# A change to a kernel

A Trainium2 kernel in Tile. Each change is traced through the code before it is run; then its result is given, and at the end why.

## The inputs

From the reference program:

~~~python
D_MODEL = 2048
BATCH = 1
SEQ = 256
DEPTH = 1
BLK = 128
EPS = 1e-6
NEG = -1e30
TINY = 1e-30
FORCE = 1e4
A_DILATIONS = (1, 4, 16)
A_WINDOWS = (128, 512, 2048)
A_GROUPS = 3
A_HEADS = 4
A_HD = 128
B_HEADS = 16
B_KV = 2
B_REP = B_HEADS // B_KV
B_HD = 64
CMP_LEN = 32
CMP_STRIDE = 16
CMP_HIDDEN = 128
SLC_LEN = 64
N_SEL = 16
WIN = 512
N_BRANCH = 2
X_HEADS = 4
X_HD = 128
N_MEM = 256
PEER_HEADS = 8
PEER_DK = 256
N_KEYS = 128
N_EXPERTS = N_KEYS * N_KEYS
PEER_TOPK = 16
PEER_V_SCALE = 0.25
A_QKV_COLS = 3 * A_GROUPS * A_HEADS * A_HD
B_Q_COLS = B_HEADS * B_HD
B_KV_COLS = 3 * 2 * B_KV * B_HD
B_GATE_COLS = B_HEADS * 3
MERGE_COLS = N_BRANCH * D_MODEL
IN_COLS = A_QKV_COLS + B_Q_COLS + B_KV_COLS + B_GATE_COLS + MERGE_COLS
SPLITS = [A_QKV_COLS, A_QKV_COLS + B_Q_COLS, A_QKV_COLS + B_Q_COLS + B_KV_COLS, A_QKV_COLS + B_Q_COLS + B_KV_COLS + B_GATE_COLS]
kernel_name = 'hybrid_dilated_nsa_peer_block'
_drawn_inputs = setup_inputs
def setup_inputs(seed: int = 0) -> dict:
    key = jax.random.key(seed)
    ks = jax.random.split(key, 25)
    L, D = DEPTH, D_MODEL
    def nrm(k, shape, scale):
        return jax.random.normal(k, shape, jnp.float32) * scale
    def gain(k, shape):
        return 1.0 + 0.01 * jax.random.normal(k, shape, jnp.float32)
    return {
        'x': nrm(ks[0], (BATCH, SEQ, D), 1.0),
        'mem': nrm(ks[1], (BATCH, N_MEM, D), 1.0),
        'norm_mix': gain(ks[2], (L, D)),
        'w_in': nrm(ks[3], (L, D, IN_COLS), D ** -0.5),
        'w_cmp_k1': nrm(ks[4], (L, CMP_LEN * B_HD, CMP_HIDDEN), (CMP_LEN * B_HD) ** -0.5),
        'w_cmp_k2': nrm(ks[5], (L, CMP_HIDDEN, B_HD), CMP_HIDDEN ** -0.5),
        'pe_cmp_k': nrm(ks[6], (L, CMP_LEN, B_HD), 0.1),
        'w_cmp_v1': nrm(ks[7], (L, CMP_LEN * B_HD, CMP_HIDDEN), (CMP_LEN * B_HD) ** -0.5),
        'w_cmp_v2': nrm(ks[8], (L, CMP_HIDDEN, B_HD), CMP_HIDDEN ** -0.5),
        'pe_cmp_v': nrm(ks[9], (L, CMP_LEN, B_HD), 0.1),
        'w_up_a': nrm(ks[10], (L, A_HEADS * A_HD, D), (A_HEADS * A_HD) ** -0.5),
        'w_up_b': nrm(ks[11], (L, B_HEADS * B_HD, D), (B_HEADS * B_HD) ** -0.5),
        'w_out': nrm(ks[12], (L, D, D), D ** -0.5),
        'norm_x': gain(ks[13], (L, D)),
        'norm_mem': gain(ks[14], (L, D)),
        'w_xq': nrm(ks[15], (L, D, X_HEADS * X_HD), D ** -0.5),
        'w_xkv': nrm(ks[16], (L, D, 2 * X_HEADS * X_HD), D ** -0.5),
        'w_xo': nrm(ks[17], (L, X_HEADS * X_HD, D), (X_HEADS * X_HD) ** -0.5),
        'norm_ffn': gain(ks[18], (L, D)),
        'w_pq': nrm(ks[19], (L, D, PEER_HEADS * PEER_DK), D ** -0.5),
        'sub_keys1': nrm(ks[20], (L, N_KEYS, PEER_DK // 2), (PEER_DK // 2) ** -0.5),
        'sub_keys2': nrm(ks[21], (L, N_KEYS, PEER_DK // 2), (PEER_DK // 2) ** -0.5),
        'expert_u': nrm(ks[22], (L, N_EXPERTS, D), D ** -0.5),
        'expert_v': nrm(ks[23], (L, N_EXPERTS, D), PEER_V_SCALE),
        'norm_final': gain(ks[24], (D,)),
    }
def setup_inputs(seed=0):
    import zlib
    import numpy as np
    out = dict(_drawn_inputs(seed))
    spreads = {}
    factors = {'norm_mix': 5.828,
     'pe_cmp_k': 8.0,
     'norm_x': 8.0,
     'norm_mem': 8.0,
     'norm_ffn': 34.336,
     'norm_final': 32.179}
    for name, (base, spread) in spreads.items():
        noise = np.random.default_rng([zlib.crc32(name.encode()), seed]).standard_normal(out[name].shape)
        drawn = base * np.exp(spread * noise) if base else spread * noise
        out[name] = __import__('jax').numpy.asarray(drawn.astype(out[name].dtype))
    for name, factor in factors.items():
        out[name] = (out[name] * factor).astype(out[name].dtype)
    return out
~~~

## The kernel

This version passes the check below. Parts that the changes do not touch are left out, as marked.

~~~python
from contextlib import ExitStack, contextmanager
import numpy as np
import concourse.bacc as _bacc
import concourse.bass as bass
import concourse.tile as tile
from concourse import mybir
from concourse.bass_utils import run_bass_kernel_spmd
F32 = mybir.dt.float32
R = mybir.dt.float32r
U32 = mybir.dt.uint32
AF = mybir.ActivationFunctionType
ALU = mybir.AluOpType
AX = mybir.AxisListType
PSUM = bass.MemoryType.PSUM
D = 2048
T = 256
KT = D // 128
EPS = 1e-6
NEG = -1e30
TINY = 1e-30
DIL = (1, 4, 16)
XSCALE = 128.0 ** -0.5
BSCALE = 0.125
# ... lines 24 to 34 stand in the diff
class Banks:
    def __init__(self, pool, tags):
        self.pool, self.tags, self.n = pool, tags, 0
    def tile(self, shape, dt, name):
        self.n += 1
        return self.pool.tile(shape, dt, name=name, tag=self.tags[(self.n - 1) % len(self.tags)])
def drain(gen):
    for _ in gen:
        pass
def setup(tc, I, out):
    c = Ctx()
    c.tc, c.nc, c.I, c.out = tc, tc.nc, I, out
    nc = c.nc
    c.guards = []
    def pool(name, bufs=1, space=None, side=None):
        kw = {}
        if space is not None:
            kw["space"] = space
        if side is not None:
            kw["side"] = side
        g = tc.tile_pool(name=name, bufs=bufs, **kw)
# ... lines 56 to 58 left out
    c.g_raw, c.rawp = pool("raw", 3)
    c.g_hl, c.hlp = pool("hl", 4)
    c.g_rp, c.rp = pool("rp")
    c.g_pp, c.pp = pool("ps", 1, PSUM)
    c.pj = Banks(c.pp, ["b0", "b1", "b2", "b3"])
    c.rfree = [f"rp{i}" for i in range(8)]
    c.bg = []
    c.n_tick, c.rate = 0, 1
    c.ident = c.cp.tile([128, 128], F32, name="ident")
    nc.gpsimd.dma_start(c.ident[:], I["cst"][:, 0:128])
    c.gains = c.cp.tile([128, 4, KT], F32, name="gains")
    nc.scalar.dma_start(c.gains[:], I["gains"])
    c.iota = c.cp.tile([128, 128], F32, name="iota")
    nc.gpsimd.dma_start(c.iota[:], I["cst"][:, 128:256])
# ... lines 73 to 75 left out
def rpage(c, shape, name):
    tag = c.rfree.pop(0)
    t = c.rp.tile(shape, R, name=name, tag=tag)
    return t, tag
def tick(c):
    c.n_tick += c.rate
    if c.n_tick < 1:
        return
    c.n_tick -= 1
    for g in list(c.bg):
        try:
            with c.tc.issue_after(c.last_sub):
                next(g)
            return
        except StopIteration:
            c.bg.remove(g)
def pipeline(items):
    depth = max(len(i) for i in items)
    for t in range(len(items) + depth - 1):
        for s in reversed(range(depth)):
            i = t - s
            if 0 <= i < len(items) and s < len(items[i]):
                items[i][s]()
        yield
def finish_bg(c):
    while c.bg:
        drain(c.bg.pop(0))
def split_unit(c, src, cols=512, raw=None, hl=None):
    nc = c.nc
    if raw is None:
        raw = c.rawp.tile([128, 2, 512], F32, name="raw", tag="raw")
    nc.sync.dma_start(raw[:, :, :cols], src)
    res = []
    for k in range(2):
# ... lines 110 to 114 left out
        nc.scalar.copy(h[:, :cols], raw[:, k, :cols])
        c.last_sub = nc.vector.tensor_sub(l[:, :cols], raw[:, k, :cols], h[:, :cols].bitcast(F32)).ins
        res.append((h, l))
    return res
def proj_tok(c, unit, nk, X, evac, cols=512):
    nc = c.nc
    ps = [c.pj.tile([128, 512], F32, name="pj") for _ in range(2)]
    for u in range(nk // 2):
        parts = split_unit(c, unit(u), cols)
        for k in range(2):
            kt = 2 * u + k
            h, l = parts[k]
            xh, xl = X(kt)
            for hf in range(2):
                s = slice(hf * 128, hf * 128 + 128)
# ... lines 130 to 133 left out
        tick(c)
    for hf in range(2):
        evac(hf, ps[hf])
def first_x(c, X):
    c.xz = c.cp.tile([128, 512], R, name="xz")
    c.nc.scalar.copy(c.xz[:, 0:256], X(0)[0].bitcast(F32))
    c.nc.scalar.activation(c.xz[:, 256:512], c.ident[:, 0:1].to_broadcast([128, 256]), AF.Copy, scale=0.0)
def proj_col(c, unit, nk, X, evac, step, pre=None):
    nc = c.nc
    ps = [c.pj.tile([128, 2, 256], F32, name="pj") for _ in range(2)]
    for u in range(nk // 2):
        if pre is not None:
            pre(u)
        parts = split_unit(c, unit(u))
        for k in range(2):
            kt = 2 * u + k
            h, l = parts[k]
            xh, xl = X(kt)
            for j in range(4):
                s = slice(j * 128, j * 128 + 128)
# ... lines 154 to 164 left out
def sumsq(c, ss, hf, nb, x, tmp):
    nc = c.nc
    if hf == 0:
        nc.scalar.activation(tmp[:, 0, :], x, AF.Square, accum_out=ss[:, hf, nb:nb + 1])
    else:
        nc.vector.scalar_tensor_tensor(tmp[:, 1, :], x, 1.0, x, ALU.mult, ALU.mult,
                                       accum_out=ss[:, hf, nb:nb + 1])
def rstd_of(c, ss, name):
    nc = c.nc
    ms = c.cp.tile([128, 2], F32, name=name + "_ms", tag="ms", bufs=2)
    rs = c.cp.tile([128, 2], F32, name=name + "_rs", tag="rs", bufs=2)
    nc.vector.reduce_sum(ms[:], ss[:], axis=AX.X)
    nc.vector.tensor_scalar(ms[:], ms[:], 1.0 / D, EPS, ALU.mult, ALU.add)
    nc.gpsimd.tensor_tensor(rs[:], ms[:], c.mhalf[:], op=ALU.pow)
    return rs
def rstd_row(c, rs, psp, pstag, name):
    nc = c.nc
    ps = psp.tile([128, 512], F32, name=pstag)
    for hf in range(2):
        nc.tensor.matmul(ps[:, hf * 128:hf * 128 + 128], rs[:, hf:hf + 1].to_broadcast([128, 128]), c.ident[:],
                         start=True, stop=True)
    row = c.cp.tile([128, 256], F32, name=name, tag="rsrow", bufs=2)
    nc.scalar.copy(row[:], ps[:, 0:256])
    return row
@contextmanager
def tc_after(c, insts):
    with ExitStack() as st:
        for i in insts:
            st.enter_context(c.tc.issue_after(i))
        yield
def new_ss(c, name):
    return c.cp.tile([128, 2, 4], F32, name=name, tag="ss", bufs=2)
def gain_T(c, src, dst, gi, nb, psp, pstag, qs=(0, 1)):
    nc = c.nc
    for q in qs:
        ps = psp.tile([128, 2, 256], F32, name=pstag)
        for k in range(2):
            o = (q * 2 + k) * 128
            for hf in range(2):
                nc.tensor.transpose(ps[:, k, hf * 128:hf * 128 + 128], src(hf)[:, o:o + 128], c.ident[:])
# ... lines 205 to 214 left out
def phase1(c):
    nc, I, pool = c.nc, c.I, c.pool
    c.g_p1, p1 = pool("p1")
    c.g_pr, pr = pool("pr", side="right")
    free = [(p1, f"pg{i}") for i in range(21)] + [(pr, f"pr{i}") for i in range(8)]
    def page(shape, name, dt=F32):
        p, tag = free.pop(0)
        return p.tile(shape, dt, name=name, tag=tag), (p, tag)
    scp, trp, pvp = Banks(c.pp, ["s0", "s1"]), Banks(c.pp, ["tr"]), Banks(c.pp, ["pv"])
    cst = I["cst"]
    tmp, tmp_s = page([128, 2, 512], "sqtmp")
    xs = [page([128, 2, 512], f"x{nb}") for nb in range(4)]
    for nb in range(4):
        for hf in range(2):
# ... lines 229 to 231 left out
    N = lambda kt: (nT[kt // 4][0][0][:, kt % 4, :], nT[kt // 4][1][0][:, kt % 4, :])
    xsrc = lambda hf, nb: xs[nb][0][:, hf, :]
    ss = new_ss(c, "ss0")
    for nb in range(4):
        last = gain_T(c, lambda hf, nb=nb: xsrc(hf, nb), N, 0, nb, c.pj, "pj")
    with tc_after(c, last):
        for nb in range(4):
# ... lines 239 to 243 left out
    tk = lambda: tick(c)
# ... lines 245 to 248 left out
    free.extend(s for _, s in xs)
# ... lines 250 to 270 left out
        for _ in range(6):
            yield
        for nb in range(4):
# ... lines 274 to 281 left out
        for nb in range(4):
# ... lines 283 to 300 left out
    free.extend(s for _, s in mem)
    attA, attB = pool("att", 2, side="right")
    ya = [page([128, 4, 256], "yah", R), page([128, 4, 256], "yal", R)]
    def item_a(hf, h, sh):
# ... lines 305 to 309 left out
        def scores():
            banks = [scp.tile([128, 2, 256], F32, name="sc") for _ in range(2)]
            sc = [banks[g // 2][:, g % 2, :nk] for g in range(3)]
            for g in range(3):
                nc.tensor.matmul(sc[g], aq[g][0][:, h, q0:q0 + 128], ak[g][0][:, h, 0:nk],
                                 start=True, stop=True)
            S = v["S"] = attB.tile([128, 4, 256], F32, name="S")
            st = v["st"] = attB.tile([128, 8], F32, name="st", bufs=4)
            for g in range(3):
                nc.vector.scalar_tensor_tensor(S[:, g, :nk], dmask[:, g, c0:], -A_SLOPES[g * 4 + h] / XSCALE,
                                               sc[g], ALU.mult, ALU.add)
            nc.vector.reduce_max(st[:, 0:1], S[:, 0:3, :nk], axis=AX.XY)
            nc.vector.tensor_scalar_mul(st[:, 1:2], st[:, 0:1], -XSCALE)
# ... lines 323 to 327 left out
        def flip():
            PT = v["PT"] = attB.tile([128, 8, 128], F32, name="PT")
            for i0 in range(0, len(pairs), 4):
                grp = pairs[i0:i0 + 4]
                tr = trp.tile([128, 4, 128], F32, name="tr")
# ... lines 333 to 335 left out
        def values():
            if h == 0:
                sh["pv"] = pvp.tile([128, 4, 128], F32, name="pv")
                sh["O"] = attB.tile([128, 4, 128], F32, name="O", bufs=1)
            pv = sh["pv"]
# ... lines 341 to 344 left out
        def out_t():
            tr = trp.tile([128, 4, 128], F32, name="tr")
# ... lines 347 to 352 left out
        for hf in range(2):
# ... lines 354 to 356 left out
        free.extend(s for _, s in aq + ak + av)
        yield
    c.bg.append(attn_a())
    c.rate = 0.5
# ... lines 361 to 376 left out
    def compress():
# ... lines 378 to 387 left out
        for which in range(2):
            w2s.append(attB.tile([128, 128], F32, name="w2"))
            nc.gpsimd.dma_start(w2s[-1][:], I["w2"][which])
            pes.append(attB.tile([128, 16], F32, name="pe"))
            nc.gpsimd.dma_start(pes[-1][:], I["pe"][which])
        yield
        for which in range(2):
            w1 = w1s[which]
            ps = trp.tile([128, 512], F32, name="tr")
            nc.tensor.matmul(ps[:, 0:256], perm[:], kvT[:, which, :], start=True, stop=True)
            X, X_s = page([128, 16, 32], "X")
# ... lines 399 to 410 left out
            hp = pvp.tile([128, 512], F32, name="pv")
# ... lines 412 to 436 left out
    def item_c(hf, sh):
        q0 = hf * 128
        v = {}
        def scores():
            cs = trp.tile([128, 16, 16], F32, name="tr")
            for r in range(8):
                nc.tensor.matmul(cs[:, 2 * r:2 * r + 2, :].rearrange("p a b -> p (a b)"),
                                 bq[r // 4][0][:, r % 4, q0:q0 + 128], kc[:], start=True, stop=True)
            Sc = v["Sc"] = attB.tile([128, 16, 16], F32, name="Sc", bufs=1)
            st = v["st"] = attB.tile([128, 2, 16], F32, name="cst16")
            nc.vector.scalar_tensor_tensor(Sc[:].rearrange("p a b -> p (a b)"), cs[:].rearrange("p a b -> p (a b)"),
                                           BSCALE, cmask[:, 128 + hf * 256:384 + hf * 256], ALU.mult, ALU.add)
            nc.vector.reduce_max(st[:, 0, :], Sc[:], axis=AX.X)
            nc.vector.tensor_sub(Sc[:], Sc[:], st[:, 0, :][:, :, None].to_broadcast([128, 16, 16]))
# ... lines 451 to 463 left out
            ct = trp.tile([128, 2, 128], F32, name="tr")
# ... lines 465 to 469 left out
    def item_b(hf, r, sh):
# ... lines 471 to 475 left out
        def scores():
            sc = [scp.tile([128, 2, 256], F32, name="sc") for _ in range(2)]
            for g in range(2):
                p = slice(g * 64, g * 64 + 64)
                for br in range(2):
                    nc.tensor.matmul(sc[g][:, br, :nk], bq[r // 4][0][p, r % 4, q0:q0 + 128],
                                     kvT[p, 2 + br, 0:nk], start=True, stop=True)
            S = v["S"] = attB.tile([128, 4, 256], F32, name="S")
            st = v["st"] = attB.tile([128, 4, 4], F32, name="stb")
            for g in range(2):
                nc.vector.scalar_tensor_tensor(
                    S[:, 2 * g:2 * g + 2, :nk], dmask[:, 3, c0:][:, None, :].to_broadcast([128, 2, nk]),
                    -B_SLOPES[g * 8 + r] / BSCALE, sc[g][:, :, :nk], ALU.mult, ALU.add)
            nc.vector.reduce_max(st[:, 0, :], S[:, :, :nk], axis=AX.X)
            nc.vector.tensor_scalar_mul(st[:, 1, :], st[:, 0, :], -BSCALE)
# ... lines 491 to 502 left out
        def flip():
            PT = v["PT"] = attB.tile([128, 8, 128], F32, name="PT")
            for i0 in range(0, len(pairs), 4):
                tr = trp.tile([128, 4, 128], F32, name="tr")
# ... lines 507 to 509 left out
        def values():
            if r % 4 == 0:
                sh["pv"] = pvp.tile([128, 4, 128], F32, name="pv")
            pv = sh["pv"]
# ... lines 514 to 526 left out
        c.rate = 0.5
        items = []
        for hf in range(2):
# ... lines 530 to 534 left out
    c.rate = 1
    mgen = {}
    for b in range(8):
        t = page([128, 2, 512], f"mg{b}")
        mg.append(t)
        def ev(hf, ps, t=t):
# ... lines 541 to 543 left out
    free.extend([s for _, s in bq] + [kvT_s, vtok_s, dmask_s, cmask_s])
# ... lines 545 to 550 left out
    xr = [page([128, 2, 512], f"xr{nb}") for nb in range(4)]
    for nb in range(4):
        nc.gpsimd.dma_start(xr[nb][0][:], I["x"][:, nb * 512:nb * 512 + 512].rearrange("(h p) f -> p h f", p=128))
# ... lines 554 to 561 left out
    def mix_T(nb):
        ga = mg[nb][0]
        for q in range(2):
            ps = trp.tile([128, 2, 256], F32, name="tr")
            for k in range(2):
                for hf in range(2):
                    o = (2 * q + k) * 128
                    nc.tensor.transpose(ps[:, k, hf * 128:hf * 128 + 128], ga[:, hf, o:o + 128], c.ident[:])
            split_ps(c, mx[nb][0][0][:, 2 * q:2 * q + 2, :], mx[nb][1][0][:, 2 * q:2 * q + 2, :], ps[:])
    for nb in range(4):
        ga, gb = mg[nb][0], mg[4 + nb][0]
        proj_tok(c, lambda u, b=nb: I["w_up_a"][b, u], 4, YA, gate_ev(ga))
        if nb:
            mix_T(nb - 1)
        proj_tok(c, lambda u, b=nb: I["w_up_b"][b, u], 8, YB, gate_ev(gb))
        for hf in range(2):
# ... lines 578 to 582 left out
    xk, xk_s = page([128, 4, 256], "xk")
    def last_mix():
        yield
        mix_T(3)
    c.rate = 1
    c.bg.append(last_mix())
    first_x(c, M)
    proj_col(c, lambda u: I["w_xkv"][0, u], KT, M, to_cols(xk, norm_m["row"]), tk)
    finish_bg(c)
    free.extend(s for _, s in mg + ya + yb)
    xv, xv_s = page([128, 2, 512], "xv")
    xq, xq_s = page([128, 4, 256], "xq")
    xn = [(page([128, 4, 256], f"xnh{i}", R), page([128, 4, 256], f"xnl{i}", R)) for i in range(4)]
# ... lines 596 to 599 left out
    for nb in range(4):
        proj_tok(c, lambda u, b=nb: I["w_out"][b, u], KT, MX, add_ev(xr[nb][0]))
        def x_T(nb=nb):
            gain_T(c, lambda hf: hsrc(hf, nb), XN, 1, nb, trp, "tr")
            if nb == 0:
                first_x(c, XN)
            for hf in range(2):
                sumsq(c, ssx, hf, nb, hsrc(hf, nb), tmp)
            if nb == 3:
                norm_x["rs"] = rstd_of(c, ssx, "nx")
                norm_x["row"] = rstd_row(c, norm_x["rs"], trp, "tr", "rowx")
# ... lines 611 to 614 left out
    def last_x():
        yield
        x_T()
    c.bg.append(last_x())
    xqp = []
    proj_col(c, lambda u: I["w_xq"][0, u], KT, XN, lambda i, ps: xqp.append(ps), tk)
# ... lines 621 to 626 left out
    for hf in range(2):
        q0 = hf * 128
        sc = [scp.tile([128, 2, 256], F32, name="sc") for _ in range(2)]
        for h in range(4):
            nc.tensor.matmul(sc[h // 2][:, h % 2, :], xq[:, h, q0:q0 + 128], xk[:, h, :], start=True, stop=True)
        S = attB.tile([128, 4, 256], F32, name="S")
        st = attB.tile([128, 4, 4], F32, name="stb")
        for i in range(2):
            nc.vector.reduce_max(st[:, 0, 2 * i:2 * i + 2], sc[i][:], axis=AX.X)
        nc.vector.tensor_scalar_mul(st[:, 1, :], st[:, 0, :], -XSCALE)
        for h in range(4):
            nc.scalar.activation(S[:, h, :], sc[h // 2][:, h % 2, :], AF.Exp, bias=st[:, 1, h:h + 1], scale=XSCALE,
                                 accum_out=st[:, 2, h:h + 1])
        nc.vector.reciprocal(st[:, 3, :], st[:, 2, :])
        xatt.append((S, st))
    proj_tok(c, lambda u: I["w_xkv"][1, u], KT, M, to_tok(xv, norm_m["rs"]))
    for hf in range(2):
# ... lines 644 to 646 left out
        for i0 in range(2):
            tr = trp.tile([128, 4, 128], F32, name="tr")
            for i in range(4):
                h, mt = 2 * i0 + i // 2, i % 2
                nc.tensor.transpose(tr[:, i, :], S[:, h, mt * 128:mt * 128 + 128], c.ident[:])
            (nc.scalar.copy if i0 else nc.vector.tensor_copy)(PT[:, 4 * i0:4 * i0 + 4, :], tr[:])
        pv = c.pj.tile([128, 4, 128], F32, name="pv")
        O = attB.tile([128, 4, 128], F32, name="O")
        for h in range(4):
            for mt in range(2):
                nc.tensor.matmul(pv[:, h, :], PT[:, 2 * h + mt, :], xv[:, mt, h * 128:h * 128 + 128],
                                 start=mt == 0, stop=mt == 1)
            if h % 2:
                nc.scalar.activation(O[:, h, :], pv[:, h, :], AF.Copy, scale=st[:, 3, h:h + 1])
            else:
                nc.vector.tensor_scalar_mul(O[:, h, :], pv[:, h, :], st[:, 3, h:h + 1])
        xatt[hf] = O
    for hf in range(2):
        q0 = hf * 128
        tr = Banks(c.pp, [("tr", "pv")[hf]]).tile([128, 4, 128], F32, name="tr")
        for h in range(4):
            nc.tensor.transpose(tr[:, h, :], xatt[hf][:, h, :], c.ident[:])
        split_ps(c, xo[0][0][:, :, q0:q0 + 128], xo[1][0][:, :, q0:q0 + 128], tr[:])
# ... lines 670 to 674 left out
    def f_T(nb):
        gain_T(c, lambda hf: hsrc(hf, nb), c.FN, 3, nb, trp, "tr")
        if nb == 0:
            first_x(c, c.FN)
        for hf in range(2):
            sumsq(c, ssf, hf, nb, hsrc(hf, nb), tmp)
        nc.sync.dma_start(c.h3[:, nb * 512:nb * 512 + 512].rearrange("(h p) f -> p h f", p=128), xr[nb][0][:])
    def last_f():
        yield
        f_T(3)
        c.rsf = rstd_of(c, ssf, "nf")
        c.rowf = rstd_row(c, c.rsf, trp, "tr", "rowf")
    for nb in range(4):
        proj_tok(c, lambda u, b=nb: I["w_xo"][b, u], 4, XO, add_ev(xr[nb][0]))
        if nb < 3:
            f_T(nb)
    c.rfree += [xo[0][1], xo[1][1]]
    fT += [rpage(c, [128, 2, 2, 256], f"f{i}") for i in (6, 7)]
    c.bg.append(last_f())
    c.pq0 = []
    proj_col(c, lambda u: I["w_pq"][0, u], KT, c.FN, lambda i, ps: c.pq0.append(ps), tk)
    finish_bg(c)
    attX.__exit__(None, None, None)
    for g in (c.g_p1, c.g_pr):
        g.__exit__(None, None, None)
def phase2(c):
    nc, I, pool = c.nc, c.I, c.pool
    g_s2, sp = pool("s2")
    g_ga, gap = pool("ga")
    g_w, wp = pool("wt")
    wta = wp.tile([128, NE1, NA], F32, name="wta")
    flat = wta[:].rearrange("p e n -> p (e n)")
    g_q, qp = pool("rt", side="right")
    skp, gpp = Banks(c.pp, ["s0", "s1"]), Banks(c.pp, ["tr", "pv"])
    up = Banks(c.pp, ["b0", "b1", "b2", "b3", "tr", "pv"])
    eT = [sp.tile([128, NA], F32, name=f"eT{i}") for i in range(3)]
    state = {"E": 0, "N": 0, "wtb": None}
    selm = sp.tile([128, SELW], F32, name="selm")
    nc.gpsimd.dma_start(selm[:], I["sel"])
    grp = []
    o = 0
    for gi, (t0, n, k) in enumerate(GROUPS):
        cc = 128 // k
        grp.append({"t0": t0, "n": n, "k": k, "cc": cc, "mask": selm[:, o:o + k], "sum": selm[:, o + k:o + k + 128],
                    "idx": sp.tile([128, cc], U32, name=f"idx{gi}"), "gate": sp.tile([128, cc], F32, name=f"gate{gi}"),
                    "a": sp.tile([128, cc], F32, name=f"a{gi}"), "rs": sp.tile([128, 1], F32, name=f"rs{gi}")})
        o += k + 128
    identr = qp.tile([128, 128], R, name="identr")
    nc.scalar.copy(identr[:], c.ident[:])
    sk = qp.tile([128, 2, 128], F32, name="sk")
    nc.gpsimd.dma_start(sk[:], I["sub_keys"])
    rep = qp.tile([128, len(GROUPS), 128], F32, name="rep")
    nc.gpsimd.dma_start(rep[:], I["rep"])
    for gi, g in enumerate(grp):
        g["rep"] = rep[:, gi, :]
    v = qp.tile([128, 2, 16, 16], F32, name="v")
    ix = qp.tile([128, 2, 16, 16], U32, name="ix")
# ... lines 732 to 818 stand in the diff
            nc.tensor.transpose(ps[:], ef[:, i, :], c.ident[:])
            nc.scalar.copy(eT[i][:, hf * 128:hf * 128 + na], ps[:, 0:na])
        yield
    def paced(ins):
        c.tc.add_manual_dep(ins.ins, c.last_sub.name, SYNC, reason="pace")
    def rows(g):
        x = g["x"] = gap.tile([128, D], F32, name="gx", tag="gx", bufs=2)
        gn = gap.tile([128, D], F32, name="ga", tag="ga", bufs=GA)
        for k in range(g["k"]):
            paced(nc.gpsimd.dma_start(x[k * g["n"]:(k + 1) * g["n"], :], c.h3[g["t0"]:g["t0"] + g["n"], :]))
        paced(nc.gpsimd.dma_start(gn[:], I["norm_ffn"].to_broadcast([128, D])))
        return lambda: nc.vector.scalar_tensor_tensor(x[:], x[:], g["rs"][:], gn[:], ALU.mult, ALU.mult)
    def fetch(g, i, table, use):
        t = gap.tile([128, D], F32, name="ga", tag="ga", bufs=GA)
        paced(nc.gpsimd.indirect_dma_start(out=t[:], out_offset=None, in_=table,
                                           in_offset=bass.IndirectOffsetOnAxis(ap=g["idx"][:, i:i + 1], axis=0)))
        return lambda: use(g, i, t)
    def dot(g, i, t):
        nc.vector.scalar_tensor_tensor(t[:], t[:], 1.0, g["x"][:], ALU.mult, ALU.mult, accum_out=g["a"][:, i:i + 1])
        if i == g["cc"] - 1:
            nc.scalar.activation(g["a"][:], g["a"][:], AF.Gelu_apprx_tanh)
            nc.vector.tensor_mul(g["a"][:], g["a"][:], g["gate"][:])
    def add(g, i, t):
        if i == 0:
            if g is grp[0]:
                g["acc"] = gap.tile([128, D], F32, name="acc", tag="gx", bufs=2)[:]
            else:
                o = 6144 + D * (grp.index(g) - 1)
                g["acc"] = flat[:, o:o + D]
            nc.vector.tensor_scalar_mul(g["acc"], t[:], g["a"][:, 0:1])
        else:
            nc.vector.scalar_tensor_tensor(g["acc"], t[:], g["a"][:, i:i + 1], g["acc"], ALU.mult, ALU.add)
    steps = []
    for g in grp:
        steps.append(lambda g=g: rows(g))
# ... lines 854 to 859 stand in the diff
            wait.append(st())
            if len(wait) == GA:
                wait.pop(0)()
            yield
        for w in wait:
            w()
    gq = []
    def gtick():
        state["unit"] = state.get("unit", 0) + 1
        if not gq:
            return
        if "rate" not in state:
            state["rate"] = len(steps) / (504 - state["unit"])
            state["g"] = 0.0
        state["g"] += state["rate"]
        while state["g"] >= 1 and gq:
            state["g"] -= 1
            drainstep()
    def drainstep():
        try:
            next(gq[0])
        except StopIteration:
            gq.pop(0)
    def spread():
# ... lines 884 to 890 stand in the diff
            for j in range(4):
                n = n0 + j
                oh1 = sp.tile([128, 128], F32, name="oh1", bufs=6)
                oh2 = sp.tile([128, 128], F32, name="oh2", bufs=6)
                nc.vector.tensor_scalar(oh1[:], c.iota[:], eT[0][:, n:n + 1], None, ALU.is_equal)
                nc.vector.tensor_scalar(oh2[:], c.iota[:], eT[1][:, n:n + 1], eT[2][:, n:n + 1],
                                        ALU.is_equal, ALU.mult)
                nc.tensor.matmul(gp[:, j, :], oh1[:], oh2[:], start=True, stop=True)
            gv = gp[:].rearrange("p n e -> p e n")
            ns = slice(n0, n0 + 4)
            Ea, Eb = min(state["E"], NE1), max(state["E"] - NE1, 0)
            if Ea:
                nc.vector.tensor_mul(wta[:, :Ea, ns], wta[:, :Ea, ns], gv[:, :Ea, :])
            if Ea < NE1:
                nc.scalar.copy(wta[:, Ea:, ns], gv[:, Ea:NE1, :])
            if Eb:
                nc.vector.tensor_mul(wtb[:, :Eb, ns], wtb[:, :Eb, ns], gv[:, NE1:NE1 + Eb, :])
            if Eb < 128 - NE1:
                nc.scalar.copy(wtb[:, Eb:, ns], gv[:, NE1 + Eb:, :])
# ... lines 910 to 917 stand in the diff
        if b:
            res = []
            proj_col(c, lambda u, b=b: I["w_pq"][b, u], KT, c.FN, lambda i, ps: res.append(ps), tk)
        for i in range(2):
# ... lines 922 to 937 stand in the diff
                ps = skp.tile([128, 3, NA], F32, name="sc")
                for k in range(n):
                    for i in range(2):
                        nc.tensor.matmul(ps[:, k, :], identr[:], c.FN(k0 + k)[i][:, 0:NA], start=i == 0 and k == 0,
# ... lines 942 to 953 stand in the diff
        t = p.tile([128, 2, 512], F32, name="raw", tag=tag)
        nc.sync.dma_start(t[:], src)
        return t
    c.rate = 2
    for b in range(32):
# ... lines 959 to 965 stand in the diff
                if b == 0:
                    nc.scalar.copy(x, wta[:, kt, :])
                    x = wta[:, kt, :]
                for j in range(4):
                    c.last_sub = nc.tensor.matmul(ps[j][:, 0:NA], raw[:, k, j * 128:j * 128 + 128], x,
                                                  start=kt == 0, stop=kt == KT - 1).ins
            for _ in range(2 if c.rate > 1 else 1):
                tick(c)
            gtick()
        while e0 >= NE1 and state["wtb"] is None:
            tick(c)
        Nd = state["N"]
        for j in range(4):
            e = e0 + j
            wt = wta[:, e, :] if e < NE1 else state["wtb"][:, e - NE1, :]
            if Nd:
                gl = sp.tile([128, NA], F32, name="gl", bufs=3)
                nc.scalar.activation(gl[:, :Nd], ps[j][:, :Nd], AF.Gelu_apprx_tanh)
                nc.vector.tensor_mul(wt[:, :Nd], wt[:, :Nd], gl[:, :Nd])
            if Nd < NA:
                nc.scalar.activation(wt[:, Nd:], ps[j][:, Nd:NA], AF.Gelu_apprx_tanh)
        state["E"] = e0 + 4
    finish_bg(c)
    order = [up.tags[(up.n + i) % 6] for i in range(6)]
    tags, spare = ["tr", "pv"] + order[:4], order[4:]
    yt = [c.pp.tile([128, 512], F32, name=f"y_{t}", tag=t) for t in tags]
# ... lines 992 to 997 stand in the diff
        c.last_sub = nc.tensor.matmul(o, raw[:, d // 4 % 2, d % 4 * 128:d % 4 * 128 + 128], wt,
                                      start=e == 0 and d % 3 == 0, stop=e == 127, skip_group_check=True).ins
    kept = {}
    for e in range(128):
        for u in range(2):
            raw = load(I["v"][e, u])
            for d in range(8 * u, 8 * u + 8):
                if e < 126:
                    mm(e, d, raw)
                else:
                    kept[e, d] = raw
            gtick()
        if e == 44:
            for nb in range(4):
                nc.gpsimd.dma_start(hres[nb], c.h3[:, nb * 512:nb * 512 + 512].rearrange("(h p) f -> p h f", p=128))
            for i in range(2):
                nc.gpsimd.dma_start(gb[i], I["norm_final"][:, i * 1024:i * 1024 + 1024].to_broadcast([128, 1024])
                                    .rearrange("p (a b) -> p a b", a=2))
    while gq:
        drainstep()
    ysb = [c.hlp.tile([128, 512], F32, name="ysb", tag="wh") for i in range(4)]
    ysb += [c.hlp.tile([128, 512], F32, name="ysb", tag="wl") for i in range(2)]
    sq = c.rawp.tile([128, 2, 512], F32, name="sq", tag="raw")
    fin = c.cp.tile([128, 2, 8], F32, name="fin")
    ss, rs = [fin[:, hf, 0:4] for hf in range(2)], [fin[:, hf, 5:6] for hf in range(2)]
    n1 = NA - 128
    def close(i):
        ds = range(3 * i, min(3 * i + 3, KT))
        for d in ds:
            for e in (126, 127):
                mm(e, d, kept[e, d])
        w = len(ds) * NA
        (nc.scalar.copy if i % 2 else nc.vector.tensor_copy)(ysb[i][:, 0:w], yt[i][:, 0:w])
    def turn(nb):
        zt = (spare, tags[0:2], tags[2:4], spare)[nb]
        z = [c.pp.tile([128, 512], F32, name=f"z{h}", tag=zt[h]) for h in range(2)]
# ... lines 1034 to 1048 stand in the diff
        nc.vector.reduce_sum(ms, ss[hf], axis=AX.X)
        nc.vector.tensor_scalar(ms, ms, 1.0 / D, EPS, ALU.mult, ALU.add)
        nc.gpsimd.tensor_tensor(rs[hf], ms, c.mhalf[:, 0:1], op=ALU.pow)
    def norm(hf, nb):
        x = hres[nb][:, hf, :]
        if nb == 0:
            nc.scalar.activation(x, x, AF.Copy, scale=rs[hf])
            nc.gpsimd.tensor_mul(x, x, gb[0][:, 0, :])
        else:
            nc.vector.scalar_tensor_tensor(x, x, rs[hf], gb[nb // 2][:, nb % 2, :], ALU.mult, ALU.mult)
    def store(hf, nb):
        nc.sync.dma_start(c.out[0, hf * 128:hf * 128 + 128, nb * 512:nb * 512 + 512], hres[nb][:, hf, :])
    close(0)
    close(1)
    turn(0)
    close(2)
    turn(1)
    close(3)
# ... lines 1067 to 1070 left out
    for hf in range(2):
        stat(hf)
    for hf in range(2):
        for nb in (0, 1, 2, 3):
            norm(hf, nb)
    for hf in range(2):
        for nb in (1, 2, 3, 0):
            store(hf, nb)
    for g in (g_w, g_ga, g_s2, state["g2"]):
        g.__exit__(None, None, None)
def build(tc, I, out):
    c = setup(tc, I, out)
# ... lines 1083 to 1088 left out
def units(w, nb, cols=512):
    k = w.shape[0]
    return np.ascontiguousarray(w.reshape(k // 256, 2, 128, nb, cols).transpose(3, 0, 2, 1, 4))
def constants():
# ... lines 1093 to 1098 left out
    for i, dil in enumerate(DIL):
# ... lines 1100 to 1102 left out
    for hf in range(2):
# ... lines 1104 to 1112 left out
def selections():
    row, cols = np.arange(128), []
    for t0, n, k in GROUPS:
        cols.append((row[:, None] // n) == np.arange(k)[None, :])
        cols.append((row[:, None] % n) + t0 - 128 == row[None, :])
    rep = [row[:, None] == t0 - 128 + row[None, :] % n for t0, n, _ in GROUPS]
    return np.concatenate(cols, 1).astype(np.float32), np.stack(rep, 1).astype(np.float32)
def pack(inp):
# ... lines 1121 to 1151 left out
    a["sel"], a["rep"] = selections()
    a["norm_final"] = np.ascontiguousarray(f("norm_final")[None, :])
    return a
def kernel(**inputs):
    nc = _bacc.Bacc("TRN2", target_bir_lowering=False, num_devices=1)
    arrays = pack(inputs)
    I = {k: nc.dram_tensor(f"in_{k}_dram", v.shape, mybir.dt.from_np(v.dtype), kind="ExternalInput").ap()
         for k, v in arrays.items()}
    out = nc.dram_tensor("out_0_dram", [1, T, D], F32, kind="ExternalOutput").ap()
    with tile.TileContext(nc) as tc:
        build(tc, I, out)
    r = run_bass_kernel_spmd(nc, [{f"in_{k}_dram": v for k, v in arrays.items()}], core_ids=[0])
    return r.results[0]["out_0_dram"]
~~~

## The check

Each version is built for the chip and then run in the instruction-level simulator with its race detector on. The run must end, and the outputs must be finite and agree with the reference within bounds. A version can fail by a data race, a semaphore race, a deadlock, NaN or inf, wrong values, a read of memory that it has not written, or a refusal by the build. The simulator fills memory that was never written with NaN and refuses most reads of bytes that still belong to an earlier tile. Tile gives a tile its slot at its first write; tiles of one tag take their slots in the order in which the code first writes them, while other ready work may be reordered; a deadlock over slots is found when the kernel is built.

## Change 1, to the kernel above

~~~diff
--- before.py
+++ after.py
@@ -24,11 +24,13 @@
 A_SLOPES = [float(np.float32(2.0 ** (-8.0 * (i + 1) / 12))) for i in range(12)]
 B_SLOPES = [float(np.float32(2.0 ** (-8.0 * (i + 1) / 16))) for i in range(16)]
 ROW_NAMES = ("norm_mix", "norm_x", "norm_mem", "norm_ffn")
-NA = 168
-GROUPS = ((192, 64, 2), (176, 16, 8), (168, 8, 16))
+NA = 160
+GROUPS = ((192, 64, 2), (160, 32, 4))
 SELW = sum(k + 128 for _, _, k in GROUPS)
-NE1 = 79
+NE1 = 76
+NPF = 7
 GA = 3
+LAG = 6
 SYNC = mybir.DependencyInfo(mybir.DependencyClass.Sync, mybir.DependencyReason.DATA)
 class Ctx:
     pass
@@ -732,87 +734,83 @@
     ixf = qp.tile([128, 2, 16, 16], F32, name="ixf")
     vs = qp.tile([128, 2, 8, 16], F32, name="vs")
     ci = qp.tile([128, 2, 8, 16], U32, name="ci")
+    cands = {}
     def top16(vals, idx, src, tmp):
         nc.vector.max(vals[:, 0:8], src)
         nc.vector.max_index(idx[:, 0:8], vals[:, 0:8], src)
         nc.vector.match_replace(tmp, vals[:, 0:8], src, -3.0e38)
         nc.vector.max(vals[:, 8:16], tmp)
         nc.vector.max_index(idx[:, 8:16], vals[:, 8:16], tmp)
-    def route_keys(b, sb):
-        for hf in (1, 0):
-            for j in range(4):
-                a = 4 * b + j
-                tmp = qp.tile([128, 256], F32, name="tmp", bufs=2)
-                top16(v[:, hf, a, :], ix[:, hf, a, :], sb[:, hf, j, :], tmp[:, 0:128])
-                yield
-    def route_sums(hf):
-        def item(h):
-            w = {}
-            def sums():
-                w["c"] = qp.tile([128, 16, 16], F32, name="cand", bufs=2)
-                nc.gpsimd.tensor_tensor(w["c"][:], v[:, hf, 2 * h, :][:, :, None].to_broadcast([128, 16, 16]),
+    efs = [qp.tile([128, 4, 128], F32, name=f"ef{hf}") for hf in range(2)]
+    def route(b, hf, sb):
+        for j in range(4):
+            a = 4 * b + j
+            tmp = qp.tile([128, 256], F32, name="tmp", bufs=2)
+            top16(v[:, hf, a, :], ix[:, hf, a, :], sb[:, j, :], tmp[:, 0:128])
+            if j % 2:
+                h = a // 2
+                cand = qp.tile([128, 16, 16], F32, name=f"cand{hf}", bufs=2)
+                nc.gpsimd.tensor_tensor(cand[:], v[:, hf, 2 * h, :][:, :, None].to_broadcast([128, 16, 16]),
                                         v[:, hf, 2 * h + 1, :][:, None, :].to_broadcast([128, 16, 16]), op=ALU.add)
-            def best():
-                tmp = qp.tile([128, 256], F32, name="tmp", bufs=2)
-                top16(vs[:, hf, h, :], ci[:, hf, h, :], w["c"][:].rearrange("p a b -> p (a b)"), tmp[:])
-            return [sums, best]
-        yield from pipeline([item(h) for h in range(8)])
+                cands[h, hf] = cand
+            yield
+        nc.vector.tensor_copy(ixf[:, hf, 4 * b:4 * b + 4, :], ix[:, hf, 4 * b:4 * b + 4, :])
+        for h in (2 * b, 2 * b + 1):
+            tmp = qp.tile([128, 256], F32, name="tmp", bufs=2)
+            top16(vs[:, hf, h, :], ci[:, hf, h, :], cands.pop((h, hf))[:].rearrange("p a b -> p (a b)"), tmp[:])
+            yield
+        cif = ci[:, hf, 2 * b:2 * b + 2, :].rearrange("p b c -> p (b c)")
+        for s in range(2):
+            iu = qp.tile([128, 32], U32, name="iu", bufs=2)
+            fl = qp.tile([128, 32], F32, name="fl", bufs=2)
+            if s == 0:
+                nc.vector.tensor_single_scalar(iu[:], cif, 4, op=ALU.logical_shift_right)
+            else:
+                nc.vector.tensor_single_scalar(iu[:], cif, 15, op=ALU.bitwise_and)
+            nc.vector.tensor_copy(fl[:], iu[:])
+            eq = qp.tile([128, 32, 16], F32, name="eq", bufs=2)
+            nc.vector.tensor_tensor(eq[:], fl[:][:, :, None].to_broadcast([128, 32, 16]),
+                                    c.iota[:, 0:16][:, None, :].to_broadcast([128, 32, 16]), op=ALU.is_equal)
+            for k in range(2):
+                h = 2 * b + k
+                nc.vector.tensor_tensor(eq[:, 16 * k:16 * k + 16, :], eq[:, 16 * k:16 * k + 16, :],
+                                        ixf[:, hf, 2 * h + s, :][:, None, :].to_broadcast([128, 16, 16]), op=ALU.mult)
+            nc.vector.reduce_sum(efs[hf][:, s, b * 32:b * 32 + 32], eq[:], axis=AX.X)
+            yield
     def assign(hf):
-        nc.vector.tensor_copy(ixf[:, hf].rearrange("p b c -> p (b c)"), ix[:, hf].rearrange("p b c -> p (b c)"))
-        ef = qp.tile([128, 4, 128], F32, name="ef", bufs=1)
+        ef = efs[hf]
         gs = qp.tile([128, 2, 8], F32, name="gs")
         g3 = ef[:, 2, :].rearrange("p (a c) -> p a c", c=16)
         v3 = vs[:, hf, :, :]
         nc.vector.tensor_sub(g3, v3, v3[:, :, 0:1].to_broadcast([128, 8, 16]))
         nc.scalar.activation(g3, g3, AF.Exp)
+        if hf == 1:
+            nc.vector.scalar_tensor_tensor(ef[:, 3, :], ef[:, 0, :], 128.0, ef[:, 1, :], ALU.mult, ALU.add)
         yield
         nc.vector.reduce_sum(gs[:, 0, :], g3, axis=AX.X)
         nc.vector.reciprocal(gs[:, 1, :], gs[:, 0, :])
         nc.vector.tensor_mul(g3, g3, gs[:, 1, :][:, :, None].to_broadcast([128, 8, 16]))
-        fl = []
-        for s in range(2):
-            iu = qp.tile([128, 128], U32, name="iu")
-            fl.append(qp.tile([128, 128], F32, name=f"fl{s}"))
-            cif = ci[:, hf].rearrange("p b c -> p (b c)")
-            if s == 0:
-                nc.vector.tensor_single_scalar(iu[:], cif, 4, op=ALU.logical_shift_right)
-            else:
-                nc.vector.tensor_single_scalar(iu[:], cif, 15, op=ALU.bitwise_and)
-            nc.vector.tensor_copy(fl[s][:], iu[:])
-        yield
-        for s in range(2):
-            for h4 in range(4):
-                eq = qp.tile([128, 32, 16], F32, name="eq", bufs=2)
-                nc.vector.tensor_tensor(eq[:], fl[s][:, h4 * 32:h4 * 32 + 32][:, :, None].to_broadcast([128, 32, 16]),
-                                        c.iota[:, 0:16][:, None, :].to_broadcast([128, 32, 16]), op=ALU.is_equal)
-                for k in range(2):
-                    h = 2 * h4 + k
-                    nc.vector.tensor_tensor(eq[:, 16 * k:16 * k + 16, :], eq[:, 16 * k:16 * k + 16, :],
-                                            ixf[:, hf, 2 * h + s, :][:, None, :].to_broadcast([128, 16, 16]), op=ALU.mult)
-                nc.vector.reduce_sum(ef[:, s, h4 * 32:h4 * 32 + 32], eq[:], axis=AX.X)
-                yield
-        if hf == 1:
-            nc.vector.scalar_tensor_tensor(ef[:, 3, :], ef[:, 0, :], 128.0, ef[:, 1, :], ALU.mult, ALU.add)
-            for g in grp:
-                k, cc = g["k"], g["cc"]
-                pr = skp.tile([128, 1], F32, name="sc")
-                nc.tensor.matmul(pr[:], g["rep"], c.rsf[:, 1:2], start=True, stop=True)
-                nc.scalar.copy(g["rs"][:], pr[:])
-                ps = skp.tile([128, 2, 128], F32, name="sc")
-                nc.tensor.matmul(ps[:].rearrange("p a b -> p (a b)"),
-                                 g["rep"],
-                                 ef[:, 2:4, :].rearrange("p a b -> p (a b)"), start=True, stop=True)
-                for i in range(2):
-                    m = qp.tile([128, k, cc], F32, name="gm", bufs=1)
-                    nc.vector.tensor_tensor(m[:], ps[:, i, :].rearrange("p (k c) -> p k c", k=k),
-                                            g["mask"][:, :, None].to_broadcast([128, k, cc]), op=ALU.mult)
-                    if i == 0:
-                        nc.vector.reduce_sum(g["gate"][:], m[:].rearrange("p k c -> p c k"), axis=AX.X)
-                    else:
-                        r = qp.tile([128, cc], F32, name="gr", bufs=1)
-                        nc.vector.reduce_sum(r[:], m[:].rearrange("p k c -> p c k"), axis=AX.X)
-                        nc.vector.tensor_copy(g["idx"][:], r[:])
-                yield
+        for _ in range(LAG):
+            yield
+        for g in grp if hf == 1 else ():
+            k, cc = g["k"], g["cc"]
+            pr = skp.tile([128, 1], F32, name="sc")
+            nc.tensor.matmul(pr[:], g["rep"], c.rsf[:, 1:2], start=True, stop=True)
+            nc.scalar.copy(g["rs"][:], pr[:])
+            ps = skp.tile([128, 2, 128], F32, name="sc")
+            nc.tensor.matmul(ps[:].rearrange("p a b -> p (a b)"), g["rep"],
+                             ef[:, 2:4, :].rearrange("p a b -> p (a b)"), start=True, stop=True)
+            for i in range(2):
+                m = qp.tile([128, k, cc], F32, name="gm", bufs=1)
+                nc.vector.tensor_tensor(m[:], ps[:, i, :].rearrange("p (k c) -> p k c", k=k),
+                                        g["mask"][:, :, None].to_broadcast([128, k, cc]), op=ALU.mult)
+                if i == 0:
+                    nc.vector.reduce_sum(g["gate"][:], m[:].rearrange("p k c -> p c k"), axis=AX.X)
+                else:
+                    r = qp.tile([128, cc], F32, name="gr", bufs=1)
+                    nc.vector.reduce_sum(r[:], m[:].rearrange("p k c -> p c k"), axis=AX.X)
+                    nc.vector.tensor_copy(g["idx"][:], r[:])
+            yield
         na = min(128, NA - 128 * hf)
         for i in range(3):
             ps = skp.tile([128, 128], F32, name="sc")
@@ -854,6 +852,19 @@
         steps += [lambda g=g, i=i: fetch(g, i, I["ur"], dot) for i in range(g["cc"])]
     for g in grp:
         steps += [lambda g=g, i=i: fetch(g, i, I["vr"], add) for i in range(g["cc"])]
+    steps.insert(len(steps) - grp[1]["cc"] + 8, lambda: fold(grp[0]))
+    def fold(g):
+        for nb in range(4):
+            z = c.pp.tile([128, 512], F32, name="zf", tag=state["spare"][nb % 2])
+            r = share_sums(g, z, nb)
+            x = state["hres"][nb][r, 1, :]
+            nc.vector.tensor_add(x, x, z[r, :])
+        return lambda: None
+    def share_sums(g, z, nb):
+        r = slice(g["t0"] - 128, g["t0"] - 128 + g["n"])
+        nc.tensor.matmul(z[r, :], g["sum"][:, r], g["acc"][:, nb * 512:nb * 512 + 512], start=True, stop=True,
+                         skip_group_check=True)
+        return r
     def gathered():
         wait = []
         for st in steps:
@@ -884,7 +895,7 @@
         g_q.__exit__(None, None, None)
         state["g2"], wbp = pool("wtb", side="right")
         wtb = state["wtb"] = wbp.tile([128, 128 - NE1, NA], F32, name="wtb")
-        c.rate = 0.5
+        c.rate = (NA // 4 + 1) / (236 - state["unit"])
         up.tags = ["b0", "b1", "b2", "b3", "s0", "s1"]
         for n0 in range(0, NA, 4):
             gp = gpp.tile([128, 4, 128], F32, name="gp")
@@ -910,8 +921,21 @@
             state["N"] = n0 + 4
             yield
     c.rate = 1
-    keys = []
-    tk = lambda: tick(c)
+    front = []
+    page = lambda o, n=1024: flat[:, 16 * NA + o:16 * NA + o + n]
+    pf = [page(1024 * i).rearrange("p (a b) -> p a b", a=2) for i in range(NPF)]
+    ahead = []
+    def tk():
+        state["pq"] = state.get("pq", 0) + 1
+        if state["pq"] % 3 == 0 and len(ahead) < NPF:
+            i = len(ahead)
+            nc.sync.dma_start(pf[i], I["u"][i // 8, i % 8])
+            ahead.append(pf[i])
+        tick(c)
+        tick(c)
+    def last():
+        yield from assign(0)
+        yield from spread()
     for b in range(4):
         qt = qp.tile([128, 4, 256], F32, name="qt", bufs=1)
         res = c.pq0
@@ -922,16 +946,24 @@
             nc.vector.tensor_mul(qt[:, 2 * i:2 * i + 2, :], res[i][:],
                                  c.rowf[:, None, :].to_broadcast([128, 2, 256]))
         def scores(b=b, qt=qt):
-            sb = qp.tile([128, 2, 4, 128], F32, name="sb", bufs=2)
-            for hf in range(2):
+            sb = [page(1024 * NPF + 512 * b, 512).rearrange("p (a b) -> p a b", a=4),
+                  qp.tile([128, 4, 128], F32, name="sb", bufs=2)]
+            for hf in (1, 0):
                 ps = skp.tile([128, 4, 128], F32, name="sc")
                 for j in range(4):
                     nc.tensor.matmul(ps[:, j, :], qt[:, j, hf * 128:hf * 128 + 128], sk[:, j % 2, :],
                                      start=True, stop=True)
-                nc.scalar.copy(sb[:, hf, :, :], ps[:])
+                nc.scalar.copy(sb[hf][:], ps[:])
+            c.bg.append(route(b, 0, sb[0]))
+            if b == 3:
+                c.bg.append(last())
             yield
-            yield from route_keys(b, sb)
-        c.bg.append(scores())
+            yield from route(b, 1, sb[1][:])
+            if b == 3:
+                yield from assign(1)
+                gq.append(gathered())
+        front.append(scores())
+        c.bg.insert(sum(g in front for g in c.bg), front[-1])
         if b == 0:
             for k0 in range(0, KT, 3):
                 n = min(3, KT - k0)
@@ -942,12 +974,8 @@
                                          stop=i == 1, skip_group_check=True)
                 nc.vector.tensor_mul(wta[:, k0:k0 + n, :], ps[:, 0:n, :],
                                      c.rowf[:, None, 0:NA].to_broadcast([128, n, NA]))
-    def begin():
-        gq.append(gathered())
-        yield
-    c.bg += [route_sums(1), assign(1), begin(), route_sums(0), assign(0), spread()]
     xr = [c.rp.tile([128, 6, NA], F32, name=f"xr{i}", tag=f"rp{i}") for i in range(3)]
-    raws = Banks(None, [(c.rawp, "raw")] * 3 + [(c.rp, f"rp{i}") for i in range(3, 8)])
+    raws = Banks(None, [(c.rawp, "raw")] * 3 + [(c.rp, f"rp{i}") for i in range(3, 8)] + [(sp, "rawx")])
     def load(src):
         raws.n += 1
         p, tag = raws.tags[(raws.n - 1) % len(raws.tags)]
@@ -959,7 +987,8 @@
         e0 = 4 * b
         ps = [up.tile([128, 512], F32, name="up") for _ in range(4)]
         for u in range(8):
-            raw = load(I["u"][b, u])
+            i = 8 * b + u
+            raw = ahead[i] if i < len(ahead) else load(I["u"][b, u])
             for k in range(2):
                 kt = 2 * u + k
                 x = xr[kt // 6][:, kt % 6, :]
@@ -992,6 +1021,7 @@
     wpage = lambda i: flat[:, i * 1024:i * 1024 + 1024].rearrange("p (a b) -> p a b", a=2)
     hres = [wpage(i) for i in range(4)]
     gb = [wpage(4 + i) for i in range(2)]
+    state["spare"], state["hres"] = spare, hres
     def mm(e, d, raw):
         wt = wta[:, e, :] if e < NE1 else state["wtb"][:, e - NE1, :]
         o = yt[d // 3][:, d % 3 * NA:d % 3 * NA + NA]
@@ -1034,15 +1064,14 @@
         y = [ysb[d // 3][:, d % 3 * NA:d % 3 * NA + NA] for d in range(4 * nb, 4 * nb + 4)]
         for i in range(4):
             nc.tensor.transpose(z[0][:, i * 128:i * 128 + 128], y[i][:, 0:128], c.ident[:])
-        for j, g in enumerate(grp):
-            nc.tensor.matmul(z[1][:], g["sum"], g["acc"][:, nb * 512:nb * 512 + 512], start=j == 0,
-                             stop=j == len(grp) - 1, skip_group_check=True)
-            for i in range(4 if j == 0 else 0):
-                nc.tensor.matmul(z[1][0:n1, i * 128:i * 128 + 128], y[i][:, 128:NA], c.ident[:],
-                                 start=False, stop=False, skip_group_check=True)
+        for i in range(4):
+            nc.tensor.matmul(z[1][0:n1, i * 128:i * 128 + 128], y[i][:, 128:NA], c.ident[:], start=i == 0, stop=True,
+                             skip_group_check=True)
+        share_sums(grp[1], z[1], nb)
         for hf in range(2):
             x = hres[nb][:, hf, :]
-            nc.vector.tensor_add(x, x, z[hf][:])
+            n = 128 if hf == 0 else GROUPS[0][0] - 128
+            nc.vector.tensor_add(x[0:n], x[0:n], z[hf][0:n, :])
             nc.scalar.activation(sq[:, hf, :], x, AF.Square, accum_out=ss[hf][:, nb:nb + 1])
     def stat(hf):
         ms = fin[:, hf, 4:5]
~~~

### Trace

1. The hunks in order.
   - Constants: `NA` 160, two `GROUPS`, `NE1` 76, `NPF` 7, `LAG` 6.
   - Routing: one generator `route(b, hf, sb)` per block and half. Tags are `cand0`/`cand1`, `iu`, `fl`, `eq` with two bufs, and `ef0`, `ef1`.
   - `assign` is shorter, with `LAG` idle yields.
   - `steps.insert(... fold(grp[0]))` uses PSUM tags `state["spare"]`, and `share_sums` writes part of a bank.
   - `spread` sets `c.rate = (NA // 4 + 1) / (236 - state["unit"])`.
   - Front half: `pf` pages and half-0 `sb` pages lie inside `wta`, `tk` ticks twice, and `c.bg` is reordered.
   - `load` gains tag `rawx`, and the first seven units come from `ahead`.
   - The tail `turn` sums rows by partition range.

2. Shapes. Tokens 160..191 are group 1 (32x4) and 192..255 are group 0 (64x2), so `cc` is 32 and 64. `SELW` = 2+128+4+128 = 262, built by the same loop in `selections`. `eT` gets 128 columns, then 32. These agree.

3. Do the pages inside `flat` fit? `flat` has 76*160 = 12160 elements. Pages start at 2560; `pf` ends at 9728 and the four `sb` pages end at 11776. The `pf` pages serve units 0..6, all in b=0, while rows 16 and up of `wta` get block results only from b=4. The `sb` pages begin at row 60, which the blocks write at b=15. All `route(b, 0)` stand in `c.bg` before `last()`, so they are traced before `spread` copies into `wta`. This closes.

4. Space. `wta` falls by 4448 bytes, `selm` by 592; `rawx` adds 4096. `wtb` grows from 32928 to 33280 bytes in place of the closed right pool. In `qp`, `sb` falls by 4 KiB, while `cand` and `ef` add 2 KiB each. Growth is small or negative.

5. The partial-bank matmuls. In `turn`, the dense rows 0:32 start with `start=i == 0` and then use fresh columns of quadrant 0; `share_sums(grp[1], ...)` starts in rows 32:64, quadrant 1. PSUM bits are cleared per bank and quadrant by the Trainium skill's PSUM page, so neither group clears the other. Rows 64:128 of `z[1]` are unwritten, and the add stops at n = 64. `fold` reads only rows 64:128, which it writes. This closes.

6. Does `fold` come after its data? Steps number 2+64+32+64+32 = 194, and the insertion is at 170. Group 0's last add is step 161, and its use is called two steps later. Pacing ends at unit 504, so step 170 falls far past unit 346, where `hres` is loaded. This closes.

7. Interleaved routing. `tmp`, `iu`, `fl` and `eq` are made and consumed within one `next`. `cand` lives across yields, but its tag is per half and each half's routes run in sequence, two per block. `qt` has one buffer, yet the first step of each of the first three fronts runs in the following projection, before the next `qt`. The fourth row of `ef0` is unwritten, and only `hf == 1` reads it. This closes.

8. When does `spread` start? `route` has 4+2+2 = 8 yields, so a front has 9. `assign(1)` has 1+6+2+1 = 10, and `assign(0)` has 1+6+1 = 8. The body of `proj_col` that calls `step` is left out; one call per unit gives 8 calls, 16 ticks per projection. Each projection then runs 9 front steps and 7 half-0 steps. After three projections 32-21 = 11 half-0 steps remain. The U loop must run 9+10+11+8 = 38 ticks first. With 16 calls per projection, 19+8+8 = 35 remain, since `last()` and the fourth front exist only after the last projection. At two ticks per unit, the first chunk of `spread` falls in unit 19 or 17: block b=2 either way.

9. How many chunks fall inside b=2? With `c.rate = 2`, `n_tick` gains 1 net per tick, so it is near 38 when `spread` sets the rate to 41/217. Every later tick in the block therefore still runs a step. In unit 19 the range was already 2, so chunks 1 and 2 run there, then one each in units 20..23. At the end of b=2, `state["N"]` is 24.

10. Which banks does b=2 hold? `up` cycles b0,b1,b2,b3,tr,pv. b=0 takes b0..b3; b=1 takes tr,pv,b0,b1; b=2 takes b2,b3,tr,pv. So `ps[2]` is in `tr` and `ps[3]` in `pv`, both first written at unit 16, before the switch of `up.tags`. `gpp` gives chunk 1 `tr` and chunk 2 `pv`, one slot each.

11. Can chunk 2 get `pv`? It needs the last read of `ps[3]`, made after the unit loop. There, for each j, `gl = sp.tile([128, NA], F32, name="gl", bufs=3)`, then the gelu from `ps[j][:, :Nd]`, then `tensor_mul(wt[:, :Nd], wt[:, :Nd], gl[:, :Nd])`. For j = 0, 1, 2 the `gl` slots are fresh (b=0 and b=1 had `Nd` 0), so `ps[2]` is read and `tr` comes free. For j = 3 all three slots are taken, and one comes free only after the multiply of j = 0, 1 or 2.

12. Those multiplies read `wta[:, 8, 0:24]`, `wta[:, 9, 0:24]` and `wta[:, 10, 0:24]`. With `E` = 8 in the chunks of b=2, rows 8, 9 and 10 come from `nc.scalar.copy(wta[:, Ea:, ns], gv[:, Ea:NE1, :])`; columns 4..7 come from chunk 2, whose `gp` sits in `pv`. So `gl` of j=3 waits for a multiply of j=0, 1 or 2, each of those for chunk 2's copy, that for `gp` in `pv`, that for the reads of `ps[3]`, and those for `gl` of j=3. Other ready work may be moved, but nothing outside the ring frees a link.

13. Is the ring new? Before the change, the same counting gives 36+9+14+1+9+11 = 80 steps against 24 projection ticks, so `spread` started at unit 28, in b=3, which holds b0..b3. There `tr` and `pv` are free of that block's own tiles, and no ring forms.

14. Weighing. Values, space and page lifetimes hold. The certain fault is the slot ring over `gl` and `pv`, created by the earlier start of `spread`; it would be found when the kernel is built. The uncertainty is the unseen `step` rate in `proj_col`; the two natural rates both land in b=2. The forecast is a deadlock.

Verdict before the run: it deadlocks (chance of passing: 14 in 100).

### Result

The version deadlocked.

~~~text
DeadlockException: Deadlock detected!
Tile gp_10644 (needed by I-10649, InstMatmult from kernel.py::909) is waiting for a slot of tag 'pv' of pool 'ps' (bufs=1); all of that tag's slots are held by up_10560.
Tile gl_10826 (needed by I-10827, InstActivation from kernel.py::1012) is waiting for a slot of tag 'gl' (without tag= or offset=, a tile's tag is its name) of pool 's2' (bufs=3); all of that tag's slots are held by gl_10814, gl_10818, gl_10822.
Tile raw_11487 (needed by I-11488, InstDMACopy from kernel.py::983) is waiting for a slot of tag 'rp7' of pool 'rp' (bufs=1); all of that tag's slots are held by raw_11146.
Tile raw_11526 (needed by I-11527, InstDMACopy from kernel.py::983) is waiting for a slot of tag 'rawx' of pool 's2' (bufs=1); all of that tag's slots are held by raw_11180.
Tile oh1_10728 (needed by I-10730, InstTensorScalarPtr from kernel.py::906) is waiting for a slot of tag 'oh1' (without tag= or offset=, a tile's tag is its name) of pool 's2' (bufs=6); all of that tag's slots are held by oh1_10645, oh1_10650, oh1_10655, oh1_10660, oh1_10718, oh1_10723.
Tile oh2_10729 (needed by I-10731, InstTensorScalarPtr from kernel.py::907) is waiting for a slot of tag 'oh2' (without tag= or offset=, a tile's tag is its name) of pool 's2' (bufs=6); all of that tag's slots are held by oh2_10646, oh2_10651, oh2_10656, oh2_10661, oh2_10719, oh2_10724.
Tile raw_11560 (needed by I-11561, InstDMACopy from kernel.py::983) is waiting for a slot of tag 'raw' (without tag= or offset=, a tile's tag is its name) of pool 'raw' (bufs=3); all of that tag's slots are held by raw_11214, raw_11253, raw_11287.
Tile raw_11667 (needed by I-11668, InstDMACopy from kernel.py::983) is waiting for a slot of tag 'rp3' of pool 'rp' (bufs=1); all of that tag's slots are held by raw_11326.
Tile raw_11706 (needed by I-11707, InstDMACopy from kernel.py::983) is waiting for a slot of tag 'rp4' of pool 'rp' (bufs=1); all of that tag's slots are held by raw_11360.
[cut]
~~~

## Trying a fix

Steps 10 to 12 found this ring. `gp_10644`, chunk 2, waits for `pv`, held by `up_10560`, which is `ps[3]`. Its read needs `gl_10826`, whose three slots `gl_10814`, `gl_10818` and `gl_10822` hold. A fourth slot lets all four banks be read before any multiply.

~~~diff
--- before.py
+++ after.py
@@ -1009,5 +1009,5 @@
             wt = wta[:, e, :] if e < NE1 else state["wtb"][:, e - NE1, :]
             if Nd:
-                gl = sp.tile([128, NA], F32, name="gl", bufs=3)
+                gl = sp.tile([128, NA], F32, name="gl", bufs=4)
                 nc.scalar.activation(gl[:, :Nd], ps[j][:, :Nd], AF.Gelu_apprx_tanh)
                 nc.vector.tensor_mul(wt[:, :Nd], wt[:, :Nd], gl[:, :Nd])
~~~

With four `gl` slots, the gelu of j = 3 waits for no multiply of its own block, so `pv` comes free and chunk 2 can feed the multiplies. Block b=3 holds b0 to b3 and closes no such ring. The slot costs 640 bytes per partition. With `wta`, `selm`, `rawx` and `wtb` counted, the total stays slightly below the passing kernel's. The main risk is a later fault, in `fold` or the tail, that the build never reached. A pass is likely. Chance of passing: 77 in 100.

The patched version passed the check.

The run confirms that the fourth `gl` slot cures the ring and uncovers no other fault; it was not run on a chip. The forecast's "`wta`, `selm`, `rawx` and `wtb` counted" is wrong: with the slot these come to 48 bytes more. With `wtb` open, the narrower `eT` and old `gl` tiles bring the total below the passing kernel's. The patch adds no order and gives up only 640 bytes per partition.

## Why change 1 failed

The deciding rule comes from the check's statement of slots: a tile gets its slot at its first write, and a ring over slots stops the build. Switching `up.tags` inside `spread` cannot help a block whose tiles already hold `tr` and `pv`. Before the change, `spread` likely began while the open block held b0 to b3, so no ring closed; the start unit rests on left-out lines.

On a chip. The build stops while the instructions are being ordered, so no program exists and nothing reaches a chip.

The trace in hindsight. The forecast was right, by the right ring, and steps 10 to 12 decided it.

Step 4 holds: its items for `wta`, `selm`, `rawx` and `wtb`, -4448 - 592 + 4096 + 352, come to -592 bytes, with `sb`, `cand` and `ef` level in `qp`. It did not sum `iu`, `fl` and `rep`, which shrink, while `eq` keeps its size. The patched version built and passed with 640 bytes more for `gl`.

Steps 8 and 9 rested on the left-out `step` calls in `proj_col`; the exact unit numbers stay unconfirmed. Step 13's account of the earlier kernel, `spread` beginning in b=3, rests on the same lines and is not shown by the message.

To carry over. When a change makes a background generator start earlier, check which tags with few slots it shares with the foreground block then open, and whether that block's later reads wait, through a tag such as `gl`, on the generator's own output.
